# A change to a kernel

A Trainium2 kernel in Tile. Each change is traced through the code before it is run; then its result is given, and at the end why.

## The inputs

From the reference program:

~~~python
D_MODEL = 1024
BATCH = 1
SEQ = 512
DEPTH = 2
HEAD_DIM = 64
A_Q_HEADS = 8
A_KV_HEADS = 2
A_GROUP = A_Q_HEADS // A_KV_HEADS
WINDOW = 128
BLOCK = 128
B_HEADS = 8
A_WIDTH = A_Q_HEADS * HEAD_DIM
A_KV_WIDTH = A_KV_HEADS * HEAD_DIM
B_WIDTH = B_HEADS * HEAD_DIM
ATTN_WIDTH = A_WIDTH + B_WIDTH
ATTN_SPLITS = (A_WIDTH, A_KV_WIDTH, A_KV_WIDTH, B_WIDTH, B_WIDTH, B_WIDTH, B_HEADS, ATTN_WIDTH)
ATTN_IN = sum(ATTN_SPLITS)
REL_BUCKETS = 32
REL_MAX_EXACT = 16
REL_MAX_DIST = 128
LRU_WIDTH = D_MODEL
LRU_BLOCKS = 8
LRU_BLOCK_W = LRU_WIDTH // LRU_BLOCKS
CONV_WIDTH = 4
LRU_C = 8.0
N_ATTN_LAYERS = (DEPTH + 1) // 2
N_LRU_LAYERS = DEPTH // 2
EPS = 1e-6
NSA_HEADS = 8
NSA_GROUPS = 2
NSA_HPG = NSA_HEADS // NSA_GROUPS
CMP_LEN = 32
CMP_STRIDE = 16
CMP_HIDDEN = 256
SEL_BLK = 64
N_SEL = 16
WINDOW_2 = 512
DSA_HEADS = 8
DSA_KV_RANK = 128
IDX_HEADS = 8
IDX_DIM = 64
DSA_TOPK = 256
DIFF_HEADS = 8
DIFF_DIM = 64
D_FF = 4 * D_MODEL
NUM_BUCKETS = 32
MAX_DISTANCE = 128
def setup_inputs(seed=0):
    out = dict(first_inputs(seed))
    for name, value in second_inputs(seed + 1).items():
        if name != "x":
            out[name + "_2"] = value
    return out
def setup_inputs(seed=0):
    import zlib
    import numpy as np
    out = dict(_drawn_inputs(seed))
    spreads = {}
    factors = {'rel_bias': 8.0,
     'norm_g': 6.516,
     'ada_b': 2.855,
     'attn_sinks': 8.0,
     'attn_b_f': 3.394,
     'lru_conv_b': 4.838,
     'lru_b_a': 8.0,
     'lru_b_x': 8.0,
     'ada_b_2': 3.618,
     'nsa_pe_k_2': 8.0,
     'nsa_w1_k_2': 3.467,
     'nsa_w2_k_2': 3.543,
     'dsa_kv_norm_2': 8.0,
     'diff_subln_2': 8.0}
    for name, (base, spread) in spreads.items():
        noise = np.random.default_rng([zlib.crc32(name.encode()), seed]).standard_normal(out[name].shape)
        drawn = base * np.exp(spread * noise) if base else spread * noise
        out[name] = __import__('jax').numpy.asarray(drawn.astype(out[name].dtype))
    for name, factor in factors.items():
        out[name] = (out[name] * factor).astype(out[name].dtype)
    return out
~~~

## The kernel

This version passes the check below. Parts that the changes do not touch are left out, as marked.

~~~python
import math
from contextlib import ExitStack
import numpy as np
import concourse.bass as bass
import concourse.tile as tile
from concourse import mybir
from concourse._compat import with_exitstack
F32 = mybir.dt.float32
F32R = mybir.dt.float32r
AF = mybir.ActivationFunctionType
OP = mybir.AluOpType
AX = mybir.AxisListType
PSUM = bass.MemoryType.PSUM
DRAM = bass.MemoryType.DRAM
D = 1024
S = 512
KC = D // 128
NB = S // 128
# ... lines 19 to 28 left out
    return ((a, a + n),)
def _pair(base, j):
    return _t(base + j * 64, 64) + _t(base + (j + 4) * 64, 64)
def _weave(w, a):
    out, used = [], 0
    for i, x in enumerate(w):
        out.append(x)
        want = -(-(i + 1) * len(a) // len(w))
# ... lines 37 to 42 stand in the diff
    src, b = _ada_src(s)
    return [("c", src, _t(b + j * 128) + _t(b + D + j * 128), (s, j, k)) for j in range(KC) for k in range(2)]
def _ada_row(s):
    src, b = _ada_src(s)
    return [("r", src, _t(b + 2 * D + q * 256, 256), (s, q, k)) for q in range(4) for k in range(2)]
def _w(src, *tiles):
    return [("w", src, t, None) for t in tiles]
def _cols(src, start, n):
    return _w(src, *[_t(start + 128 * i) for i in range(n)])
def _tm(src, *groups):
    return [("t", src, g, k) for g in groups for k in range(2)]
def _out(src, k0, c, scale=None):
    return [("o", src, (k0 + g, half), scale) for half in range(2) for g in range(0, c, 2)]
def _mlp(l, s):
    items, k = [], 0
    for n, c in enumerate(MLP_CHUNKS):
        last = n == len(MLP_CHUNKS) - 1
        items += _cols(f"mlp_w1_2/{l}", 128 * k, c) + _out(f"mlp_w2_2/{l}", k, c, s if last else None)
        k += c
    return items
def _items():
    w = "attn_w_in/0"
    first = sum((_pair(0, j) for j in range(4)), ()) + _t(512, 256)
    c = _ada_cols(0)
    it = []
    for j in range(KC):
        it += c[2 * j:2 * j + 2] + [("k", w, first, j)]
    w0 = _tm(w, _t(2304, 8) + _t(1792, 252), _t(2044, 260)) + _cols(w, 1280, 4) + _cols(w, 768, 4)
# ... lines 71 to 77 stand in the diff
    w2 += _cols(w, 512, 2) + _cols(w, 768, 1) + _cols(w, 1024, 1)
    w2 += [("n", f"nsa_w1_{n}_2/0", (k, 4), 256) for n in "kv" for k in range(0, 16, 4)]
# ... lines 80 to 96 stand in the diff
    if kind == "o":
        return 2 * 512
    if kind == "n":
        return p[1] * extra
    return {"w": KC, "k": 1}.get(kind, KC // 2) * sum(b - a for a, b in p)
ITEMS = _items()
VECS = [("c", 8), ("c2", 8), ("ng", 16), ("adab", 6 * 16), ("cw", 32), ("cb", 8), ("ba", 8), ("bx", 8), ("lam", 8),
        ("fg", 8), ("lng", 32), ("lnb", 32), ("sub", 1), ("pek", 16), ("pev", 16), ("w2k", 128), ("w2v", 128)]
ROWS = [("fg", 1024), ("lng", 4096), ("lnb", 4096), ("gate", 6144), ("sink", 8), ("bf", 8), ("kvn", 128), ("lam", 256)]
# ... lines 106 to 112 left out
VOFF, NV = _offsets(VECS)
# ... lines 114 to 139 left out
def _arrays(i):
    def mat(src):
        name, l = src.split("/")
# ... lines 143 to 145 left out
    for kind, src, p, extra in ITEMS:
        if src == "uk_uv":
            a = np.concatenate([i["dsa_w_uk_2"][0].reshape(128, 512), i["dsa_w_uv_2"][0].reshape(128, 512)], axis=1)
        elif kind == "o":
            m = mat(src)
            if src.startswith(("attn", "ev")):
                m = m[swap]
            k, half = p
            a = m[k * 128:k * 128 + 256, half * 512:half * 512 + 512].reshape(2, 128, 512).transpose(1, 0, 2)
        elif kind == "n":
            a = mat(src)[p[0] * 128:(p[0] + p[1]) * 128].reshape(p[1], 128, extra).transpose(1, 0, 2)
        else:
            m = np.concatenate([mat(src)[:, a:b] for a, b in p], axis=1)
            a = m.reshape(KC, 128, m.shape[1]).transpose(1, 0, 2)
# ... lines 160 to 196 left out
def tile_two_blocks(ctx: ExitStack, tc: tile.TileContext, A: dict, out: bass.AP, dbg=None):
    nc = tc.nc
    V, ACT, G, PE = nc.vector, nc.scalar, nc.gpsimd, nc.tensor
    ctx.enter_context(tc.manual_schedule())
    sb = ctx.enter_context(tc.tile_pool(name="sb", bufs=1))
    pp = ctx.enter_context(tc.tile_pool(name="pp", bufs=1, space=PSUM))
    dr = ctx.enter_context(tc.tile_pool(name="dr", bufs=1, space=DRAM))
    count = [0]
    def tl(shape, tag, bufs=1, dt=F32):
        count[0] += 1
        return sb.tile(shape, dt, tag=tag, bufs=bufs, name=f"{tag}_{count[0]}")
    NPS = {"A": 4, "B": 2, "C": 2}
    def pt_(tag):
        count[0] += 1
        return pp.tile([128, 512], F32, tag=tag, bufs=NPS[tag], name=f"ps{tag}_{count[0]}")
    def buf(k, dt=F32):
        return tl([128, KC, S], f"P{k}", 1, dt)
    def new_h(k):
        return buf(k, F32R), buf(k + 1, F32R)
    def show(name, ap):
        if dbg is not None and name in dbg:
# ... lines 218 to 226 left out
    def vc(name, a=0, n=None):
        o, w = VOFF[name]
        return vec[:, o + a:o + (w if n is None else a + n)]
# ... lines 230 to 243 left out
    def small(n, tag="sm", bufs=8):
        return tl([128, n], f"{tag}{n}", bufs)
    def rsqrt(o, v):
        n = v.shape[-1]
        G.tensor_tensor(o, v, half_neg.to_broadcast([128, n]) if n > 1 else half_neg, OP.pow)
# ... lines 249 to 255 left out
    for it in ITEMS:
# ... lines 257 to 262 left out
    st = {"loaded": 0, "proc": 0, "acc": None, "go": False}
    raw, hl = {}, {}
    ready, released, done = [], set(), [False] * len(ITEMS)
# ... lines 266 to 280 left out
    def split(i):
        w = _width(ITEMS[i])
        kind, src, p, s = ITEMS[i]
# ... lines 284 to 292 left out
    def flush():
        while pend:
            pend.pop(0)()
    def ada(i):
        kind, src, p, (s, j, kh) = ITEMS[i]
# ... lines 298 to 314 left out
        if kind == "c":
            if j == 0:
                ada_col[s] = tl([128, 2, 8], "adac", 4)
            def fin():
                ps = pt_("C")
                for q in range(2):
                    PE.matmul(ps[:, q:q + 1], acc[:, q * 128:q * 128 + 128], ones[:, 0:1], start=True, stop=True)
                V.tensor_copy(ada_col[s][:, :, j], ps[:, 0:2])
        else:
# ... lines 324 to 326 left out
            def fin():
                ps = pt_("C")
                PE.matmul(ps[:, :256], ones, acc, start=True, stop=True)
                g = grow[s][:, j * 256:j * 256 + 256]
                V.scalar_tensor_tensor(g, ps[:, :256], 0.0 if s < 2 else 1.0, g, OP.add, OP.add)
# ... lines 332 to 346 left out
    class Weight:
        def __init__(self, i):
            self.i = i
            w = _width(ITEMS[i])
            if is_w[i]:
                k = {"w": KC, "t": 4, "o": 2, "k": 6}[ITEMS[i][0]]
# ... lines 353 to 357 left out
    def process():
        i = st["proc"]
        load()
        assert st["loaded"] > i and can(i), (i, ITEMS[i])
        if ITEMS[i][0] in "cr":
            ada(i)
            done[i] = True
        else:
            if is_w[i]:
                split(i)
                done[i] = True
            ready.append(i)
        st["proc"] = i + 1
        load()
    def ahead():
        while st["go"] and st["proc"] < len(ITEMS) and len(ready) < LOOK and st["loaded"] > st["proc"] and can(st["proc"]):
            process()
    def get():
        while not ready:
            process()
        w = Weight(ready.pop(0))
        ahead()
        return w
    def rel(w):
        if is_w[w.i]:
            released.add(word[w.i])
        else:
            done[w.i] = True
            load()
        ahead()
    def mm3(ps, lh, ll, rh, rl, start, stop):
        PE.matmul(ps, lh, rh, start=start, stop=False)
        PE.matmul(ps, lh, rl, start=False, stop=False)
        PE.matmul(ps, ll, rh, start=False, stop=stop)
    def fm_k(ps, w, h, k, t0=0, n=S):
        mm3(ps[:, t0:t0 + n], w.h[:, k, :], w.l[:, k, :], h[0][:, k, t0:t0 + n], h[1][:, k, t0:t0 + n], k == 0, k == KC - 1)
    def tm_half(ps, w, n, h, tb, kh):
        t = slice(tb * 128, tb * 128 + 128)
        for k in range(4):
            mm3(ps[:, :n], h[0][:, 4 * kh + k, t], h[1][:, 4 * kh + k, t], w.h[:, k, :n], w.l[:, k, :n],
                k + kh == 0, k + kh == 4)
    late, defer = [], []
    def run_late():
        while late:
            late.pop(0)()
    def run_deferred(n=None):
        for _ in range(len(defer) if n is None else n):
            defer.pop(0)()
    def fm_steps(h, ev):
        box = {}
        def a():
            n = len(defer)
# ... lines 410 to 416 stand in the diff
            rel(box["w"])
            late.append(lambda: ev(box["ps"]))
        return [a, b]
    def tm_steps(h, n, ev):
        box = {}
        def step(tb):
            def f():
                nd = len(defer)
                if tb == 0:
                    box["w"] = [get(), get()]
                ps = pt_("A")
                for kh in range(2):
                    tm_half(ps, box["w"][kh], n, h, tb, kh)
                    if tb == NB - 1:
                        rel(box["w"][kh])
                run_deferred(nd)
                late.append(lambda: ev(tb, ps))
# ... lines 434 to 442 left out
    def copy_to(dst, scale=None):
        def ev(ps):
            if scale is None:
                ACT.copy(dst, ps)
            else:
                ACT.mul(dst, ps, scale)
        return ev
    def rms(src, dst, eps):
        ss, v, rs = small(1), small(1), small(1)
        ACT.activation(dst, src, AF.Square, accum_out=ss)
# ... lines 453 to 468 stand in the diff
                    PE.transpose(ps[:, q * 256 + t * 128:q * 256 + t * 128 + 128],
                                 n[:, 2 * half + t, (2 * b + q) * 128:(2 * b + q) * 128 + 128], ident)
            for q in range(2):
                c = 2 * b + q
                f = tl([128, 512], "h32", 3)
                t = slice(half * 256, half * 256 + 256)
                ACT.activation(f[:, :256], ps[:, q * 256:q * 256 + 256], AF.Identity, bias=bc[:, c:c + 1], scale=sc[:, c:c + 1])
                if q == 0:
                    V.tensor_copy(h[0][:, c, t], f[:, :256])
                else:
                    ACT.copy(h[0][:, c, t], f[:, :256])
                V.tensor_tensor(h[1][:, c, t], f[:, :256], h[0].bitcast(F32)[:, c, t], OP.subtract)
# ... lines 481 to 483 left out
    def mod_cols(s, g, b=None):
        o, _ = VOFF["adab"]
        ab = vec[:, o + 16 * s:o + 16 * s + 16].rearrange("p (a b) -> p a b", a=2)
        t = tl([128, 2, 8], "adat", 2)
        V.tensor_tensor(t, ada_col[s], ab, OP.add)
        sc = tl([128, 2, 8], "modc", 2)
        V.tensor_scalar(sc[:, 1, :], t[:, 1, :], 1.0, None, OP.add)
        if b is None:
            V.tensor_copy(sc[:, 0, :], t[:, 0, :])
        else:
            u = small(8)
            V.tensor_tensor(u, sc[:, 1, :], b, OP.mult)
# ... lines 496 to 540 stand in the diff
        V.tensor_tensor(t, ps, grow[s][:, f], OP.mult)
        if alpha is None:
            V.tensor_tensor(x[:, tb, f], x[:, tb, f], t, OP.add)
        else:
            V.scalar_tensor_tensor(x[:, tb, f], x[:, tb, f], alpha, t, OP.mult, OP.add)
    def out_steps(s, y, k0, alpha):
        box = {}
        def step(half, tb):
            f, t = slice(half * 512, half * 512 + 512), slice(tb * 128, tb * 128 + 128)
            def go():
                if tb == 0:
                    box[half] = [get(), get()]
                ps = pt_("A")
                for k in range(4):
                    w = box[half][k // 2]
                    mm3(ps, y[0][:, k0 + k, t], y[1][:, k0 + k, t], w.h[:, k % 2, :], w.l[:, k % 2, :], k == 0, k == 3)
                    if tb == NB - 1 and k % 2:
                        rel(w)
                late.append(lambda: accumulate(s, tb, f, ps, alpha))
            return go
        return [step(half, tb) for half in range(2) for tb in range(NB)]
    def out_chunk(s, y, c, alpha):
        for half in range(2):
            pss = [pt_("A") for _ in range(NB)]
            for g in range(0, c, 2):
                w = get()
                for tb in range(NB):
                    t = slice(tb * 128, tb * 128 + 128)
                    for k in range(2):
                        mm3(pss[tb], y[0][:, g + k, t], y[1][:, g + k, t], w.h[:, k, :], w.l[:, k, :], g + k == 0, g + k == c - 1)
# ... lines 571 to 593 stand in the diff
        G.dma_start(t, row_ap(name, k * D, D))
        return t
    def affine(g, b):
        for tb in range(NB):
            G.tensor_tensor(x[:, tb, :], x[:, tb, :], g, OP.mult)
            if b is not None:
                G.tensor_tensor(x[:, tb, :], x[:, tb, :], b, OP.add)
    brow = [dr.tile([8, BAND], F32, name="brow0"), dr.tile([16, BL], F32, name="brow1")]
    brep = [dr.tile([8, 128, BAND], F32, name="brep0"), dr.tile([16, 128, BL], F32, name="brep1")]
    def bias_rows():
        oh, bsb = erow[0:33, 0:BAND + BL], erow[0:16, BAND + BL:2 * (BAND + BL)]
        parts = []
        for c0, n, o, w in ((0, 8, 0, BAND), (8, 16, BAND, 512), (8, 16, BAND + 512, BL - 512)):
            ps = pt_("A")
            PE.matmul(ps[:n, :w], tab[:, c0:c0 + n], oh[:, o:o + w], start=True, stop=True)
            parts.append((bsb[:n, o:o + w], ps[:n, :w]))
        def rest():
            for d, ps in parts:
                ACT.copy(d, ps)
            G.dma_start(brow[0], bsb[:8, :BAND])
            G.dma_start(brow[1], bsb[:16, BAND:])
        return rest
    def replicate(k):
        r0, w = brow[k][0:1, :], (BAND, BL)[k]
        G.dma_start(brep[k], bass.AP(tensor=r0.tensor, offset=r0.offset, ap=[[w, 8 + 8 * k], [0, 128], [1, w]]))
    def bias_pair(ha, hb, n=512):
        t = tl([128, 2, 512], "bias", 2)
        for k, h in enumerate((ha, hb)):
            b, w = (brep[0][h], BAND) if h < 8 else (brep[1][h - 8], BL)
            G.dma_start(t[:, k, :n], bass.AP(tensor=b.tensor, offset=b.offset + 127, ap=[[w - 1, 128], [1, n]]))
        return t
    def pipeline(units, fill=(), need=None):
        fill, n = list(fill), len(units)
        total, taken = len(fill), 0
        def pop(upto):
            nonlocal taken
            while taken < min(upto, total):
# ... lines 631 to 651 left out
        while taken < total:
# ... lines 653 to 655 left out
        PE.matmul(ps, q, k, start=True, stop=True)
# ... lines 657 to 665 left out
        ps = pt_("B")
# ... lines 667 to 669 left out
    def unit(segs, pv_blocks, coef=None, before=None, sums=None, finish=None):
# ... lines 671 to 684 left out
        def n_():
# ... lines 686 to 707 left out
    def dense_unit(qbs, q, k, v, before, pvo, coef=None, first=True, last=True, finish=None):
# ... lines 709 to 741 left out
        ps = pt_("B")
# ... lines 743 to 745 left out
        V.scalar_tensor_tensor(col0[:, 1, j:j + 1], ps[:, 1:2], one_b[:, j:j + 1], vc("ng", j, 1), OP.add, OP.mult)
# ... lines 747 to 754 left out
    held = []
# ... lines 756 to 796 left out
        ps = pt_("B")
        for tb in range(NB):
# ... lines 799 to 802 left out
    def ev_f(tb, ps):
        V.tensor_tensor(ftok[:, tb, :], ps[:, 0:8], bfrow, OP.add)
        ACT.copy(bv[:, tb, 0:252], ps[:, 8:260])
# ... lines 806 to 823 left out
    def forget_sums():
        softplus_neg(nlogf.rearrange("p a b -> p (a b)"), ftok.rearrange("p a b -> p (a b)"), 32)
        def sums():
# ... lines 827 to 846 left out
    def stage(j):
        def fin():
            ACT.copy(fa[:, j, :], pvs[j])
        return fin
    units = []
    for j in range(4):
        bt = {}
        def before(z, segs, j=j, bt=bt):
# ... lines 855 to 859 left out
        def sums(segs, m, l, j=j):
# ... lines 861 to 882 left out
    fill.append(forget_sums)
# ... lines 884 to 890 left out
    for j in range(4):
        fbt = {}
        def before(z, segs, j=j, fbt=fbt):
            if not fbt:
                t = tl([128, 2, 512], "bias", 2)
                G.dma_start(t, bass.AP(tensor=frow[0:1, :].tensor, offset=frow[0:1, :].offset + 2 * j * S,
                                       ap=[[0, 128], [S, 2], [1, S]]))
                fbt[0] = t
            for g in segs:
                b, o, n, qb = g["b"], g["o"], g["n"], g["qb"]
                G.tensor_scalar(z[:, b, o:o + n], fbt[0][:, b, :n], 1.0, nftot[:, qb, 2 * j + b:2 * j + b + 1], OP.mult, OP.add)
                G.tensor_tensor(z[:, b, o + n - 128:o + n], z[:, b, o + n - 128:o + n], cm, OP.add)
                g["bias"] = z[:, b, o:o + n]
        for qbs in QGROUPS:
            units.append(dense_unit(qbs, bq[:, j, :], bk[:, j, :], lambda b, kb, j=j: bv[:, kb, 128 * j + 64 * b:128 * j + 64 * b + 64],
# ... lines 906 to 908 left out
    def gated(c):
        def f():
            if not y:
                y.extend(new_h(0))
            t = tl([128, 512], "h32", 3)
# ... lines 914 to 917 left out
    for c in range(KC):
# ... lines 919 to 926 left out
    n1 = tl([128, NB, D], "acc")
    h = new_h(2)
    wax = [tl([128, 8, 128], "pt", 2) for _ in range(2)]
    for k in range(2):
        G.dma_start(wax[k].rearrange("p a b -> p (a b)"), A["lruw"][:, k * 1024:k * 1024 + 1024])
    sp4 = tl([128, 8], "sp4")
    softplus_neg(sp4, vc("lam"), 8)
    V.tensor_scalar(sp4, sp4, -4.0, None, OP.mult)
    hb = tl([128, 16], "hb")
    V.tensor_scalar(hb, vc("ba", 0, 16), 0.5, None, OP.mult)
    L = {}
    def lru_front(c):
        def ev(ps):
            if not L:
                L["hs"], t = buf(0), buf(1)
                L["a"], L["w"] = t[:, 0:4, :], t[:, 4:8, :]
                a = tl([128, NB, D], "acc")
                L["gx"] = a[:, 0:2, :].rearrange("p a b -> p (a b)").rearrange("p (t c) -> p t c", t=4)
# ... lines 945 to 951 stand in the diff
            def rest():
                pr, pi = pt_("B"), pt_("B")
                PE.matmul(pr, wax[0][:, c, :], xc, start=True, stop=True)
                PE.matmul(pi, wax[1][:, c, :], xc, start=True, stop=True)
                rt, t = xp[:, 512:1024], xp[:, 0:512]
                a, w, gx = (L[n][:, c % 4, :] for n in ("a", "w", "gx"))
                ACT.activation(rt, pr, AF.Tanh, bias=hb[:, c:c + 1], scale=0.5)
                it = tl([128, 512], "h32", 3)
                ACT.activation(it, pi, AF.Tanh, bias=hb[:, 8 + c:9 + c], scale=0.5)
                ACT.activation(t, rt, AF.Tanh, bias=sp4[:, c:c + 1], scale=sp4[:, c:c + 1])
                ACT.activation(a, rt, AF.Exp, bias=sp4[:, c:c + 1], scale=sp4[:, c:c + 1])
                V.scalar_tensor_tensor(gx, it, 1.0, xc, OP.add, OP.mult)
                ACT.activation(it, a, AF.Square)
                V.scalar_tensor_tensor(w, it, 1.0, t, OP.add, OP.mult)
            defer.append(rest)
        return ev
    def lru_scan(c4):
        def f():
            for c in range(c4, c4 + 4):
                ACT.activation(L["w"][:, c % 4, :], L["w"][:, c % 4, :], AF.Sqrt, scale=-0.25)
            for c in range(c4, c4 + 4):
# ... lines 973 to 989 stand in the diff
        def ev(ps):
            th = tl([128, 512], "h32", 3)
            ACT.activation(th, ps, AF.Tanh, scale=0.5)
            V.scalar_tensor_tensor(th, th, 1.0, ps, OP.add, OP.mult)
            V.scalar_tensor_tensor(L["hs"][:, c, :], L["hs"][:, c, :], 0.5, th, OP.mult, OP.mult)
        return ev
    for c in range(KC):
        a, b = fm_steps(h, lru_gate(c))
        a()
        if c == 0:
            lru_scan(4)()
        b()
        if c == KC - 1:
            y = new_h(2)
            for k in range(KC - 1):
                split_to(y, k, L["hs"][:, k, :])
        run_late()
    split_to(y, KC - 1, L["hs"][:, KC - 1, :])
    run(out_steps(1, y, 0, None))
    h = new_h(0)
# ... lines 1010 to 1015 left out
    def ev_first(tb, ps):
# ... lines 1017 to 1022 left out
        ACT.activation(gt[:, tb, :], ps[:, 200:224], AF.Tanh, scale=0.5)
        b6, mv, v = small(6), small(2), small(1)
# ... lines 1025 to 1028 left out
        rs = small(1)
        rsqrt(rs, v)
        V.scalar_tensor_tensor(ik2[:, 1, :], ps[:, 72:200], rs, kvn, OP.mult, OP.mult)
        def tr():
            pb = pt_("B")
            for q in range(2):
                PE.transpose(pb[:, q * 128:q * 128 + 128], ik2[:, q, :], ident)
            ACT.copy(ikT[:, tb * 128:tb * 128 + 128], pb[:, 0:128])
            ACT.copy(ckT[:, tb * 128:tb * 128 + 128], pb[:, 128:256])
        defer.append(tr)
    def iq_to(j):
        def ev(ps):
            if not B2:
# ... lines 1042 to 1059 stand in the diff
    nq, dq = fa[:, 0:4, :], fa[:, 4:8, :]
    iq, kh_ = fb[:, 0:4, :], fb[:, 4:8, :]
    V.tensor_scalar(gt, gt, 0.5, 0.5, OP.mult, OP.add)
    fm_group(h, [iq_to(2), iq_to(3)])
    ac = tl([128, NB, D], "acc")
    vh = ac[:, 0:2, :].rearrange("p a b -> p (a b)").rearrange("p (t c) -> p t c", t=NB)
    iscr = ac[:, 2:4, :].rearrange("p a b -> p (a b)")
    isc = {1: iscr[:, 0:256], 2: iscr[:, 256:640], 3: iscr[:, 640:1152]}
    rounds = []
    def top_round(qb, last):
        def f():
            m8 = small(8)
# ... lines 1072 to 1076 left out
    def index_steps():
        def step(qb, jp):
            n = 128 * qb + 128
            def f():
                pss = [pt_("A"), pt_("A")]
                for b in range(2):
                    qk(pss[b][:, :n], iq[halves(b), jp, qb * 128:qb * 128 + 128], ikT[halves(b), 0:n])
                def after():
                    for b in range(2):
                        t = tl([128, 512], "h32", 3)
                        ACT.activation(t[:, :n], pss[b][:, :n], AF.Relu)
# ... lines 1088 to 1092 left out
                    if jp == 3:
                        V.tensor_tensor(isc[qb][:, n - 128:n], isc[qb][:, n - 128:n], cm, OP.subtract)
                        for r in range(TOPK // 8):
                            rounds.append(top_round(qb, r == TOPK // 8 - 1))
                late.append(after)
            return f
        return [step(qb, jp) for qb in (3, 2, 1) for jp in range(4)]
    def top(n):
        for _ in range(min(n, len(rounds))):
            rounds.pop(0)()
    xw = {}
    def ev_window(name):
        def ev(ps):
# ... lines 1106 to 1110 left out
            for g in range(2):
                for a in range(2):
                    src = z[:, g, 16 * a:16 * a + 496].rearrange("p (n r t) -> p r n t", r=8, t=2)[:, :, :, 0]
                    G.tensor_tensor(xw[name][:, 8 * a:8 * a + 8, g, :], src,
                                    vc("pe" + name, 8 * a, 8)[:, :, None].to_broadcast([128, 8, NCMP]), OP.add)
        return ev
    idx = index_steps()
    for k, ev in enumerate((ev_window("k"), ev_window("v"), copy_to(ksT), copy_to(kwT))):
# ... lines 1119 to 1129 left out
    def compress(name):
        pss = [pt_("A"), pt_("A")]
# ... lines 1132 to 1148 left out
        ACT.activation(t, t, AF.Tanh, scale=math.sqrt(2.0 / math.pi))
        if name == "k":
            V.scalar_tensor_tensor(u, t, 1.0, u, OP.add, OP.mult)
            def fin():
                ps = pt_("C")
                for g in range(2):
                    for mt in range(2):
                        PE.matmul(ps[halves(g), 0:NCMP], vc("w2k", 64 * mt, 64), u[:, mt, g * NCMP:g * NCMP + NCMP],
                                  start=mt == 0, stop=mt == 1)
                V.tensor_scalar(kcT[:, 0:NCMP], ps[:, 0:NCMP], 0.5, None, OP.mult)
        else:
# ... lines 1160 to 1165 left out
            def fin():
                ps = pt_("C")
                for g in range(2):
                    for mt in range(2):
                        PE.matmul(ps[:, 64 * g:64 * g + 64], hv[:, mt, g].rearrange("p a b -> p (a b)"), vc("w2v", 64 * mt, 64),
                                  start=mt == 0, stop=mt == 1)
                V.tensor_scalar(vcr.rearrange("p a b -> p (a b)"), ps[:, 0:128], 0.5, None, OP.mult)
# ... lines 1173 to 1191 left out
        ps = pt_("A")
        PE.matmul(ps, ukv[:, jp * 128:jp * 128 + 128], ckT, start=True, stop=True)
        ACT.copy(kh_[:, jp, :], ps)
    for tb in range(NB):
        ps = pt_("A")
# ... lines 1197 to 1203 left out
    def compressed(qb):
        def f():
            t = slice(qb * 128, qb * 128 + 128)
            pss = [pt_("A"), pt_("A")]
# ... lines 1208 to 1210 left out
            def after():
# ... lines 1212 to 1227 left out
                def fin():
                    pb = pt_("B")
                    for b in range(2):
                        PE.transpose(pb[:, b * 128:b * 128 + 128], zt[:, 0, b * 128:b * 128 + 128], ident)
                    ACT.copy(pct[:, :, t], pb[:, 0:256].rearrange("p (a b) -> p a b", a=2))
                defer.append(fin)
            late.append(after)
# ... lines 1235 to 1239 left out
    run_deferred()
    y = []
    def finish_plain(c):
        def fin():
            if not y:
                y.extend(new_h(0))
            ACT.copy(y[0][:, c, :], pvs[c])
            V.tensor_tensor(y[1][:, c, :], pvs[c], y[0].bitcast(F32)[:, c, :], OP.subtract)
        return fin
    pvs.clear()
    units = []
    for hp in range(4):
        before = causal_bias(8 + hp, 12 + hp)
# ... lines 1253 to 1269 left out
        for qbs in QGROUPS:
            units.append(dense_unit(qbs, nq[:, hp, :], ksT, lambda b, kb: vs[:, kb, 64 * b:64 * b + 64], before, pvo, coef(1), qbs == QGROUPS[0], False))
            units.append(dense_unit(qbs, nq[:, hp, :], kwT, lambda b, kb: vw[:, kb, 64 * b:64 * b + 64], before, pvo, coef(2), False, False,
                                    tail(qbs)))
    tops = []
    while rounds:
        tops.append(rounds.pop(0))
    pipeline(units, tops)
    units = []
    for j in range(4):
        bt = {}
        def before(z, segs, j=j, bt=bt):
            if not bt:
                bt[0] = bias_pair(16 + 2 * j, 17 + 2 * j)
            for g in segs:
                b, o, n, qb = g["b"], g["o"], g["n"], g["qb"]
                g["bias"] = bt[0][:, b, 512 - n:512]
                if qb:
                    G.tensor_tensor(z[:, b, o:o + n], g["bias"], isc[qb], OP.add)
                    g["bias"] = z[:, b, o:o + n]
        for qbs in QGROUPS:
            units.append(dense_unit(qbs, dq[:, j, :], kh_[:, j, :], lambda b, kb, j=j: vh[:, kb, 128 * j + 64 * b:128 * j + 64 * b + 64],
                                    before, lambda b, qb, j=j: pv_out(4 + j, b, qb),
                                    finish=finish_plain(4 + j) if qbs == QGROUPS[-1] else None))
# ... lines 1294 to 1303 stand in the diff
                if not F:
                    F.extend(new_h(kf))
                t = tl([128, 512], "h32", 3)
                ACT.activation(t, ps, AF.Relu)
# ... lines 1308 to 1322 stand in the diff
            if not D4:
# ... lines 1324 to 1338 stand in the diff
    ac = tl([128, NB, D], "acc")
    for j in range(4):
        run(tm_steps(h, 256, lambda tb, ps, j=j: (ACT.copy if tb % 2 else V.tensor_copy)(ac[:, tb, 256 * j:256 * j + 256], ps[:, :256])))
    lbuf = tl([128, 512], "h32", 3)
    lrow = lbuf[:, 0:256].rearrange("p (a b) -> p a b", a=4)
    G.dma_start(lrow.rearrange("p a b -> p (a b)"), row_ap("lam", 0, 256))
    lsum = tl([128, 4], "lsum")
    for k in range(2):
        V.scalar_tensor_tensor(lbuf[:, 256 + 64 * k:320 + 64 * k], lrow[:, 2 * k, :], 1.0, lrow[:, 2 * k + 1, :], OP.mult, OP.mult,
                               accum_out=lsum[:, k:k + 1])
# ... lines 1349 to 1353 left out
    V.tensor_scalar(subc, vc("sub"), 1.0 - LAMBDA_INIT, None, OP.mult)
    pvs.clear()
    def diff_unit(hd, qbs, before, split_steps):
        u = {}
        segs = []
        for b in range(2):
            o = 0
            for qb in qbs:
                n = 128 * qb + 128
                segs.append(dict(b=b, o=o, n=n, qb=qb))
# ... lines 1364 to 1368 left out
        def s_():
            u["ps"] = [pt_("A"), pt_("A")]
# ... lines 1371 to 1374 left out
        def m_():
            u["m"], u["l"] = small(2 * m, "sg"), small(2 * m, "sg")
            softmax_front(segs, u["z"], u["ps"], u["m"], u["l"])
        def n_():
            r = small(2 * m, "sg")
# ... lines 1380 to 1382 left out
            for i in range(m):
                c = slice(segs[i]["o"], segs[i]["o"] + segs[i]["n"])
# ... lines 1385 to 1389 left out
        def v_():
            if hd not in pvs:
                pvs[hd] = pt_("C")
# ... lines 1393 to 1397 left out
            if qbs == QGROUPS[0]:
                run_deferred()
            if qbs == QGROUPS[-1]:
                ps = pvs[hd]
                o = tl([128, 512], "h32", 3)
                ss = small(4, "sg")
                for q in range(NB):
                    ACT.activation(o[:, q * 128:q * 128 + 128], ps[:, q * 128:q * 128 + 128], AF.Square, accum_out=ss[:, q:q + 1])
                V.tensor_scalar(ss, ss, 1.0 / 128, 1e-5, OP.mult, OP.add)
                rs = small(4, "sg")
                rsqrt(rs, ss)
                V.tensor_tensor(o.rearrange("p (a b) -> p a b", a=NB), ps.rearrange("p (a b) -> p a b", a=NB),
                                rs[:, :, None].to_broadcast([128, NB, 128]), OP.mult)
                def fin():
                    pb = pt_("B")
                    for q in range(NB):
                        PE.transpose(pb[:, q * 128:q * 128 + 128], o[:, q * 128:q * 128 + 128], ident)
                    ACT.activation(fa[:, hd, :], pb, AF.Identity, scale=subc)
                defer.append(fin)
        u.update(P=p_, S=s_, M=m_, N=n_, T=t_, V=v_)
        return u
    y = []
    def staged(c):
        def f():
            if not y:
                y.extend(new_h(2))
# ... lines 1424 to 1427 left out
        before = causal_bias(8 + 2 * hd, 9 + 2 * hd)
        units += [diff_unit(hd, qbs, before, None) for qbs in QGROUPS]
    fill = []
    for hd in range(2, 8):
        fill += fm_steps(h, qk_to(hd, "q", -0.125)) + fm_steps(h, qk_to(hd, "k", None))
    fill += [staged(c) for c in range(4)] + out_steps(4, y, 0, ALPHA)
    pipeline(units, fill)
    run_deferred()
# ... lines 1436 to 1439 left out
    def last_fin(tb, sums):
# ... lines 1441 to 1443 left out
        nm, ss, v, rs = small(1), small(1), small(1), small(1)
        V.scalar_tensor_tensor(nm, sums[:, 0:1], sums[:, 1:2], mneg, OP.add, OP.mult)
        junk = tl([128, D], "z", 4)
        ACT.activation(junk, xt, AF.Square, bias=nm, accum_out=ss)
        V.scalar_tensor_tensor(xt, xt, nm, last_rows[0], OP.add, OP.mult)
        V.tensor_scalar(v, ss, 1.0 / D, 1e-5, OP.mult, OP.add)
        rsqrt(rs, v)
        for q in range(2):
# ... lines 1452 to 1458 stand in the diff
    nc = bacc.Bacc("TRN2", target_bir_lowering=False, num_devices=1)
    aps = {n: nc.dram_tensor(f"in_{n}", s, F32, kind="ExternalInput").ap() for n, s in shapes.items()}
    o = nc.dram_tensor("out_0", (S, D), F32, kind="ExternalOutput").ap()
    return nc, aps, o
def kernel(**inputs):
    from concourse.bass_utils import run_bass_kernel_spmd
    arrays = {n: np.ascontiguousarray(a) for n, a in _arrays({n: np.asarray(a) for n, a in inputs.items()}).items()}
# ... lines 1466 to 1470 left out
~~~

## The check

Each version is built for the chip and then run in the instruction-level simulator with its race detector on. The run must end, and the outputs must be finite and agree with the reference within bounds. A version can fail by a data race, a semaphore race, a deadlock, NaN or inf, wrong values, a read of memory that it has not written, or a refusal by the build. The simulator fills memory that was never written with NaN and refuses most reads of bytes that still belong to an earlier tile. Tile gives a tile its slot at its first write; tiles of one tag take their slots in the order in which the code first writes them, while other ready work may be reordered; a deadlock over slots is found when the kernel is built. The race detector takes semaphore waits and drains, with what follows from them, as order. Queue order serves between TensorE's matmuls and transposes, except in the row-tile case below; on another engine it does not order a compute instruction's write after an earlier compute instruction's read, whatever the distance. It also counts as data races, when nothing orders them, two engines on one PSUM bank and 32-partition quadrant, reads included; two matmuls from different row tiles of one tiling mode into one bank and quadrant; and two Pool instructions in which different Q7 cores both read or both write the same 16 partitions, the cores being counted from each operand's start partition. A wait on an engine's compute instruction covers its earlier compute instructions. Most reads of SBUF or PSUM bytes last written under another tensor's name are refused, padding included.

## Change 1, to the kernel above

~~~diff
--- before.py
+++ after.py
@@ -37,6 +37,8 @@
         out += a[used:want]
         used = want
     return out + a[used:]
+def _after(n, w, a):
+    return w[:n] + _weave(w[n:], a)
 def _ada_src(s):
     return (f"ada_w/{s}", 0) if s < 2 else (f"ada_w_2/{(s - 2) // 2}", 3 * D * (s % 2))
 def _ada_cols(s):
@@ -71,7 +73,7 @@
     w0 += _w(w, *[_pair(2312, j) for j in range(4)]) + _cols(w, 2824, 4)
     it += _weave(w0, _ada_row(0) + _ada_cols(1) + _ada_cols(2)[:8])
     it += _out("attn_w_out/0", 0, 4) + _out("attn_w_out/0", 4, 4, 0)
-    it += _weave(_cols("lru_w_in/0", 0, 16), _ada_row(1) + _ada_cols(2)[8:])
+    it += _after(4, _cols("lru_w_in/0", 0, 16), _ada_row(1) + _ada_cols(2)[8:])
     it += _out("lru_w_out/0", 0, 4) + _out("lru_w_out/0", 4, 4, 1)
     w = "ev_w_in_2/0"
     w2 = _tm(w, _t(2456, 72) + _t(1816, 128) + _t(1280, 24)) + _cols(w, 1944, 4)
@@ -80,17 +82,17 @@
     w2 += _tm(w, _t(896, 128) + _t(1152, 128))
     w2 += [("n", "uk_uv", (0, 1), 1024)]
     w2 += _w(w, *[_pair(0, j) for j in range(4)]) + _cols(w, 1304, 4)
-    it += _weave(w2, _ada_row(2) + _ada_cols(3))
+    it += _after(4, w2, _ada_row(2) + _ada_cols(3))
     it += _out("ev_w_out_2/0", 0, 4) + _out("ev_w_out_2/0", 4, 4, 2)
     m = _mlp(0, 3)
-    it += _weave(m[:8], _ada_row(3)) + _weave(m[8:-4], _ada_cols(4) + _ada_cols(5)) + m[-4:]
+    it += _after(4, m[:8], _ada_row(3)) + _weave(m[8:-4], _ada_cols(4) + _ada_cols(5)) + m[-4:]
     w = "od_w_in_2/0"
     qk = [[_t(128 * h), _t(1024 + 128 * h)] for h in range(8)]
     w4 = _w(w, *(qk[0] + qk[1])) + _tm(w, *[_t(2048 + 256 * j, 256) for j in range(4)]) + _w(w, *sum(qk[2:], []))
-    it += _weave(w4, _ada_row(4))
+    it += _after(4, w4, _ada_row(4))
     it += _out("od_w_out_2/0", 0, 4) + _out("od_w_out_2/0", 4, 4, 4)
     m = _mlp(1, 5)
-    it += _weave(m[:8], _ada_row(5)) + m[8:]
+    it += _after(4, m[:8], _ada_row(5)) + m[8:]
     return it
 def _width(it):
     kind, src, p, extra = it
@@ -410,7 +412,7 @@
             box["w"], box["ps"] = get(), pt_("A")
             for k in range(4):
                 fm_k(box["ps"], box["w"], h, k)
-            run_deferred(n)
+            run_deferred(min(n, 2))
         def b():
             for k in range(4, KC):
                 fm_k(box["ps"], box["w"], h, k)
@@ -453,16 +455,25 @@
         V.tensor_scalar(v, ss, 1.0 / D, eps, OP.mult, OP.add)
         rsqrt(rs, v)
         V.tensor_scalar(dst, src, rs, None, OP.mult)
+    def std(o, ss, eps):
+        v = small(1)
+        G.tensor_scalar(v, ss, 1.0 / D, eps, OP.mult, OP.add)
+        rsqrt(o, v)
     def layer_norm(src, sums):
-        nm, ss, v, rs = small(1), small(1), small(1), small(1)
+        nm, ss, rs = small(1), small(1), small(1)
         V.scalar_tensor_tensor(nm, sums[:, 0:1], sums[:, 1:2], mneg, OP.add, OP.mult)
         junk = tl([128, D], "z", 4)
         ACT.activation(junk, src, AF.Square, bias=nm, accum_out=ss)
-        V.tensor_scalar(v, ss, 1.0 / D, 1e-5, OP.mult, OP.add)
-        rsqrt(rs, v)
-        V.tensor_scalar(src, src, nm, rs, OP.add, OP.mult)
-    def to_h(half, n, sc, bc, h):
-        for b in range(4):
+        std(rs, ss, 1e-5)
+        return lambda: V.tensor_scalar(src, src, nm, rs, OP.add, OP.mult)
+    def rms_to(dst, src, eps):
+        ss, rs = small(1), small(1)
+        junk = tl([128, D], "z", 4)
+        ACT.activation(junk, src, AF.Square, accum_out=ss)
+        std(rs, ss, eps)
+        return lambda: V.tensor_scalar(dst, src, rs, None, OP.mult)
+    def to_h(half, n, sc, bc, h, bs=range(4)):
+        for b in bs:
             ps = pt_("B")
             for q in range(2):
                 for t in range(2):
@@ -496,45 +507,6 @@
             V.tensor_tensor(sc[:, 0, :], t[:, 0, :], u, OP.add)
         V.tensor_tensor(sc[:, 1, :], sc[:, 1, :], g, OP.mult)
         return sc[:, 1, :], sc[:, 0, :]
-    def opening(s, n, h, g, b, pieces):
-        box = {}
-        def a():
-            flush()
-            box["m"] = mod_cols(s, g, b)
-            to_h(0, n, *box["m"], h)
-        def rest():
-            ws, pss = {}, {}
-            for half in range(2):
-                if half:
-                    to_h(1, n, *box["m"], h)
-                i = 0
-                while i < len(pieces):
-                    if pieces[i][0] == "tm":
-                        n_, e = pieces[i][1]
-                        if half == 0:
-                            ws[i] = [get(), get()]
-                        for tb in (2 * half, 2 * half + 1):
-                            ps = pt_("A")
-                            for kh in range(2):
-                                tm_half(ps, ws[i][kh], n_, h, tb, kh)
-                                if tb == NB - 1:
-                                    rel(ws[i][kh])
-                            e(tb, ps)
-                        i += 1
-                        continue
-                    js = [j for j in (i, i + 1) if j < len(pieces) and pieces[j][0] == "fm"]
-                    if half == 0:
-                        for j in js:
-                            ws[j], pss[j] = get(), pt_("A")
-                    for k in range(KC):
-                        for j in js:
-                            fm_k(pss[j], ws[j], h, k, half * 256, 256)
-                    if half:
-                        for j in js:
-                            rel(ws[j])
-                            pieces[j][1](pss[j])
-                    i += len(js)
-        return a, rest
     def accumulate(s, tb, f, ps, alpha):
         flush()
         t = tl([128, 512], "h32", 3)
@@ -571,23 +543,87 @@
                 rel(w)
             for tb in range(NB):
                 accumulate(s, tb, slice(half * 512, half * 512 + 512), pss[tb], alpha)
-    def out_last(y, k0, fin, mid=None):
+    def last_product(ws, y, k0, tb, half, sums, free):
+        f, t = slice(half * 512, half * 512 + 512), slice(tb * 128, tb * 128 + 128)
+        ps = pt_("A")
+        for k in range(4):
+            w = ws[2 * half + k // 2]
+            mm3(ps, y[0][:, k0 + k, t], y[1][:, k0 + k, t], w.h[:, k % 2, :], w.l[:, k % 2, :], k == 0, k == 3)
+            if free and k % 2:
+                rel(w)
+        V.tensor_tensor_reduce(x[:, tb, f], ps, x[:, tb, f], scale=1.0, scalar=0.0, op0=OP.add, op1=OP.add,
+                               accum_out=sums[:, half:half + 1])
+    def boundary(y, k0, norm, s, n, g, b, h, pieces):
+        flush()
+        m = mod_cols(s, g, b)
+        ws = [get() for _ in range(4)]
+        st["go"] = False
+        sums = [small(2) for _ in range(NB)]
+        after = {}
+        def prod(tb, half):
+            last_product(ws, y, k0, tb, half, sums[tb], tb == NB - 1)
+            if half:
+                after[tb] = norm(tb, sums[tb])
+        def prep(k):
+            while len(ready) < k:
+                process()
+        prod(0, 0)
+        prod(0, 1)
+        prod(1, 0)
+        after[0]()
+        prod(1, 1)
+        prod(2, 0)
+        after[1]()
+        prod(3, 0)
+        to_h(0, n, *m, h, (0, 1))
+        prep(1)
+        prod(2, 1)
+        to_h(0, n, *m, h, (2, 3))
+        prep(2)
+        after[2]()
+        prod(3, 1)
+        groups, i = [], 0
+        while i < len(pieces):
+            c = 1 if pieces[i][0] == "tm" else 2
+            groups.append((pieces[i][0], pieces[i:i + c]))
+            i += c
+        wss, pss = [], {}
+        for q, (kind, ps_) in enumerate(groups):
+            wss.append([get(), get()])
+            if q == 0:
+                prep(1)
+                after[3]()
+                prep(2)
+            group_half(kind, wss[q], pss.setdefault(q, []), [e for _, e in ps_], h, 0)
+            to_h(1, n, *m, h, (2 * q, 2 * q + 1))
+        st["go"] = True
+        for q, (kind, ps_) in enumerate(groups):
+            group_half(kind, wss[q], pss[q], [e for _, e in ps_], h, 1)
+    def group_half(kind, ws, pss, evs, h, half):
+        if kind == "tm":
+            n_, e = evs[0]
+            for tb in (2 * half, 2 * half + 1):
+                ps = pt_("A")
+                for kh in range(2):
+                    tm_half(ps, ws[kh], n_, h, tb, kh)
+                    if tb == NB - 1:
+                        rel(ws[kh])
+                e(tb, ps)
+            return
+        if not half:
+            pss += [pt_("A") for _ in ws]
+        for j, w in enumerate(ws):
+            for k in range(KC):
+                fm_k(pss[j], w, h, k, half * 256, 256)
+            if half:
+                rel(w)
+                evs[j](pss[j])
+    def out_last(y, k0, fin):
         ws = [get() for _ in range(4)]
         for tb in range(NB):
-            t = slice(tb * 128, tb * 128 + 128)
             sums = small(2)
             for half in range(2):
-                f = slice(half * 512, half * 512 + 512)
-                ps = pt_("A")
-                for k in range(4):
-                    w = ws[2 * half + k // 2]
-                    mm3(ps, y[0][:, k0 + k, t], y[1][:, k0 + k, t], w.h[:, k % 2, :], w.l[:, k % 2, :], k == 0, k == 3)
-                    if tb == NB - 1 and k % 2:
-                        rel(w)
-                V.tensor_tensor_reduce(x[:, tb, f], ps, x[:, tb, f], scale=1.0, scalar=0.0, op0=OP.add, op1=OP.add,
-                                       accum_out=sums[:, half:half + 1])
-                if tb == NB - 1 and half == 0 and mid is not None:
-                    mid()
+                last_product(ws, y, k0, tb, half, sums, tb == NB - 1)
             fin(tb, sums)
     def row(name, k):
         t = tl([128, D], "bias", 2)
@@ -945,7 +981,7 @@
             xp = tl([128, D], "z", 4)
             V.memset(xp[:, 0:3], 0.0)
             ACT.copy(xp[:, 3:515], ps)
-            xc = tl([128, 512], "h32", 3)
+            xc = L["hs"][:, c, :]
             V.tensor_scalar(xc, xp[:, 3:515], vc("cw", 24 + c, 1), vc("cb", c, 1), OP.mult, OP.add)
             for j in range(3):
                 V.scalar_tensor_tensor(xc, xp[:, j:j + 512], vc("cw", 8 * j + c, 1), xc, OP.mult, OP.add)
@@ -973,17 +1009,14 @@
                 V.tensor_tensor(L["gx"][:, c % 4, :], L["gx"][:, c % 4, :], L["w"][:, c % 4, :], OP.mult)
                 V.tensor_tensor_scan(L["hs"][:, c, :], L["a"][:, c % 4, :], L["gx"][:, c % 4, :], 0.0, OP.mult, OP.add)
         return f
-    op_a, op_b = opening(1, n1, h, vc("ng", 8, 8), None, [("fm", lru_front(0)), ("fm", lru_front(1))])
-    def fin(tb, sums):
-        rms(x[:, tb, :], n1[:, tb, :], 1e-6)
-    out_last(y, 4, fin, op_a)
-    op_b()
+    boundary(y, 4, lambda tb, sums: rms_to(n1[:, tb, :], x[:, tb, :], 1e-6), 1, n1, vc("ng", 8, 8), None, h,
+             [("fm", lru_front(c)) for c in range(4)])
     show("x1", x.rearrange("p a b -> p (a b)"))
-    for c in range(2, KC):
+    for c in range(4, KC):
+        if c == 6:
+            lru_scan(0)()
         a, b = fm_steps(h, lru_front(c))
         a()
-        if c == 4:
-            lru_scan(0)()
         b()
         run_late()
     def lru_gate(c):
@@ -1042,18 +1075,8 @@
                 B2["fa"], B2["fb"] = buf(2), buf(3)
             ACT.copy(B2["fb"][:, j, :], ps)
         return ev
-    op_a, op_b = opening(2, x, h, vc("fg"), None, [("tm", (224, ev_first)), ("fm", iq_to(0)), ("fm", iq_to(1))])
-    def fin(tb, sums):
-        rms_in_place(tb)
-    def rms_in_place(tb):
-        ss, v, rs = small(1), small(1), small(1)
-        junk = tl([128, D], "z", 4)
-        ACT.activation(junk, x[:, tb, :], AF.Square, accum_out=ss)
-        V.tensor_scalar(v, ss, 1.0 / D, 1e-6, OP.mult, OP.add)
-        rsqrt(rs, v)
-        V.tensor_scalar(x[:, tb, :], x[:, tb, :], rs, None, OP.mult)
-    out_last(y, 4, fin, op_a)
-    op_b()
+    boundary(y, 4, lambda tb, sums: rms_to(x[:, tb, :], x[:, tb, :], 1e-6), 2, x, vc("fg"), None, h,
+             [("tm", (224, ev_first)), ("fm", iq_to(0)), ("fm", iq_to(1))])
     affine(row("fg", 0), None)
     show("x3", x.rearrange("p a b -> p (a b)"))
     fa, fb = B2["fa"], B2["fb"]
@@ -1294,10 +1317,10 @@
     pipeline(units, out_steps(2, y, 0, ALPHA))
     show("y2h", y[0].bitcast(F32).rearrange("p a b -> p (a b)"))
     def ln_fin(tb, sums):
-        layer_norm(x[:, tb, :], sums)
+        return layer_norm(x[:, tb, :], sums)
     def ln_cols(k):
         return vc("lng", 8 * k, 8), vc("lnb", 8 * k, 8)
-    def mlp(s, k, kh, kf, y, fin, nxt):
+    def mlp(s, k, kh, kf, y):
         h, F = new_h(kh), []
         def ev_f(c):
             def ev(ps):
@@ -1308,15 +1331,13 @@
                 V.tensor_tensor(t, t, t, OP.mult)
                 split_to(F, c, t)
             return ev
-        op_a, op_b = opening(s, x, h, *ln_cols(k), [("fm", ev_f(c)) for c in range(4)])
-        out_last(y, 4, ln_fin, op_a)
-        op_b()
+        boundary(y, 4, ln_fin, s, x, *ln_cols(k), h, [("fm", ev_f(c)) for c in range(4)])
         affine(row("lng", k), row("lnb", k))
         for n, c in enumerate(MLP_CHUNKS):
             fm_group(h, [ev_f(t) for t in range(4 if n == 0 else 0, c)])
             if n < len(MLP_CHUNKS) - 1:
                 out_chunk(s, F, c, ALPHA if n == 0 else None)
-        out_last(F, 0, fin, nxt)
+        return F
     D4 = {}
     def qk_to(c, which, scale):
         def ev(ps):
@@ -1324,15 +1345,10 @@
                 D4["q"], D4["k"] = buf(0), buf(1)
             copy_to(D4[which][:, c, :], scale)(ps)
         return ev
-    h4 = {}
-    def op4_a():
-        h4["h"] = new_h(2)
-        h4["a"], h4["b"] = opening(4, x, h4["h"], *ln_cols(1), [("fm", qk_to(0, "q", -0.125)), ("fm", qk_to(0, "k", None)),
-                                                                ("fm", qk_to(1, "q", -0.125)), ("fm", qk_to(1, "k", None))])
-        h4["a"]()
-    mlp(3, 0, 2, 0, y, ln_fin, op4_a)
-    h = h4["h"]
-    h4["b"]()
+    y = mlp(3, 0, 2, 0, y)
+    h = new_h(2)
+    boundary(y, 0, ln_fin, 4, x, *ln_cols(1), h, [("fm", qk_to(0, "q", -0.125)), ("fm", qk_to(0, "k", None)),
+                                                  ("fm", qk_to(1, "q", -0.125)), ("fm", qk_to(1, "k", None))])
     affine(row("lng", 1), row("lnb", 1))
     show("x5", x.rearrange("p a b -> p (a b)"))
     fa, fb = D4["q"], D4["k"]
@@ -1452,7 +1468,8 @@
             f = slice(q * 512, q * 512 + 512)
             V.scalar_tensor_tensor(xt[:, f], xt[:, f], rs, last_rows[1][:, f], OP.mult, OP.add)
             nc.sync.dma_start(out[tb * 128:tb * 128 + 128, f], xt[:, f])
-    mlp(5, 2, 0, 2, y, last_fin, None)
+    y = mlp(5, 2, 0, 2, y)
+    out_last(y, 0, last_fin)
 _OUT = (1, S, D)
 def _build(shapes):
     import concourse.bacc as bacc
~~~

### Trace

1. Hunks in order.
- `_after(n, w, a)` puts the first 4 weights of five groups ahead of the ada items.
- `run_deferred(min(n, 2))` in `fm_steps`.
- `std` moves variance scaling to Pool (tag `sm1`). `layer_norm` and `rms_to` return a closure. `to_h` takes a list `bs`.
- `opening` goes. `last_product`, `boundary` and `group_half` come (PSUM tags A and B, weight words, `sm1`, `sm2`, `z`).
- `xc` moves from tag `h32` to `L["hs"][:, c, :]`, tag `P0`.
- `lru_scan(0)` moves from c == 4 to c == 6.
- Layers 1 to 5 call `boundary`. `mlp` returns `F`, and the last product is `out_last(y, 0, last_fin)`.

2. Item order. Does what `boundary` gets match `ITEMS`? It gets four "o" items, then four more. `_out(src, 4, 4, s)` gives (half 0, g 0), (0, 2), (1, 0), (1, 2), and `ws[2 * half + k // 2]` picks the same. After them come: LRU, 4 columns; layer 2, `_tm` of one group = 2 "t" items, then 2 columns, as the pieces ("tm", fm, fm) need; MLP, 4 columns; od, `qk[0] + qk[1]` = q0, k0, q1, k1, matching the pieces. With `_after(4, …)` no ada item stands among them, so each `process()` in `prep` adds one entry to `ready`.

3. Is `ada_col[s]` complete at `mod_cols`, now run before the four gets? For s = 1, 2, 3, 5 the first four "o" items of the output come after the weave that holds the columns, so fetching them has processed it. For s = 4 the weave is `_weave(m[8:-4], _ada_cols(4) + _ada_cols(5))`. `_weave` puts the last ada items after its last weight, and these may be unprocessed. They belong to s = 5; columns of s = 4 lie in the first half. `flush()` stands before `mod_cols`, so pended `fin` calls are emitted. The s = 5 remainder is flushed at latest by the next `boundary`.

4. Can `assert ... can(i)` fire in `prep`? The body of `can` is left out. Name the held words n..n+3. `prod(3, 0)` runs with `free` true and releases ws[0] at k = 1, ws[1] at k = 3. Only then do `prep(1)` and `prep(2)` take n+4 and n+5: four live. `prod(3, 1)` releases n+2 and n+3. After two gets, the second `prep(1)`/`prep(2)` takes n+6 and n+7: four live again. The removed `opening` also held four words (`ws[0..3]` through half 0), so four is no new demand. If `ahead` had filled `ready` earlier, `prep` does nothing.

5. Order of normalisation. `after[0]` and `after[1]` come before `to_h(0, …, (0, 1))`, which reads n rows 0 and 1. `after[2]` follows `prod(2, 1)`, where it was made, and `after[3]` follows `prod(3, 1)`; both precede the first `to_h(1, …)`. With two groups, `(2q, 2q+1)` covers b = 0..3. Half 0 of a group reads only h columns 0..255, all written by the two `to_h(0)` calls. Half 1 starts after both groups' `to_h(1)`. Every read has its writer.

6. `sm1` slots (8). A `layer_norm` uses nm, ss, v, rs: four. Tiles of tb = 0 and 1 fill eight. tb = 2 is reached after `after[0]()` and `after[1]()`, so their last readers are written; tb = 3 needs four of the eight slots, and `after[2]` is already out. `sums` takes 4 of 8 `sm2`. In layer 2 `mv` takes 4 more of `sm2`. No slot waits on an instruction written later.

7. PSUM. Each `prod` takes one A bank, drained by `tensor_tensor_reduce` at once. Four fm pieces take 2 + 2 = 4 of 4 A banks and hold them to half 1, where nothing else asks for A. With the tm group first, half 0 uses two banks that `e` reads, fm takes two, and half 1 of tm two more. Columns 0..255 end their group (k = 7) before `k == 0` starts columns 256..511 in that bank; the Trainium skill says the start flag clears bits, not data, so the first half survives. Two groups in two banks do not disturb each other.

8. `L["hs"]` as scratch. `if not L` allocates it before `xc`. Tag `P0` is held by y[0], last read in `prod(3, 1)`, and the first write is in `group_half(…, 1)`. The four steps of the convolution write all 512 columns of row c: first a `tensor_scalar`, then three in-place updates. The matmul operands stay F32. `gx` lives in tag `acc` after n1; its first write is in `rest`, after the last `to_h(1)`.

9. LRU by hand. After `boundary`, `defer` holds rests 0..3, and four `z` tiles are live: exactly four. c = 4: `a()` runs 0 and 1, then `lru_front(4)` takes a freed `z`. c = 5: n = 3, runs 2 and 3; rest 4 stays, then ev 5 adds rest 5. c = 6: `lru_scan(0)` comes first, with rests 0..3 emitted, and rests 4 and 5 not yet; they would overwrite a/w/gx rows 0 and 1. Then `a()` runs 4 and 5. c = 7 runs 6. Gate c = 0: `a()` runs rest 7, then `lru_scan(4)`. The scan of c = 0..3 overwrites `hs` rows 0..3 after the matmuls and `gx` product that read them; Tile orders those accesses from their histories.

10. Other users of the limit of 2. `ev_first` leaves four `tr` calls. Next is `fm_group(h, [iq_to(2), iq_to(3)])`, whose body is left out; if built of `fm_steps`, two runs empty all four before `ikT` is read. `opening` also left four pending, so the tiles they hold suffice. In the od pipeline, `v_` still calls `run_deferred()` in full, so `h32` is not held longer.

11. Buffers at the other boundaries. mlp(3): y in P0/P1, h in P2/P3, `F` in P0/P1 first written in half 1, after y's last read. Layer 4: y = F, h = `new_h(2)` over the MLP's finished h; `D4` takes P0/P1 in half 1. mlp(5) mirrors it. All last readers are written before the new first writer.

12. Operands of `std`: Pool reads [128, 1] SBUF tiles, not PSUM, at start partition 0 both ways, so each core stays on its own 16 partitions. `G.tensor_scalar` with two immediates is a plain form. `out_last` calls `fin(tb, sums)` for `last_fin`, whose interface is unchanged; `ln_fin` now returns its closure and is used by `boundary` alone.

13. Weighing. No printed line shows a fault. The riskiest new access is `hs` used as convolution scratch with four pending rests; it is closed by `if c == 6: lru_scan(0)()` standing before `a()`, with 2 + 2 rests run at c = 4 and 5. What remains is the unseen bodies of `can` and `fm_group`. The forecast is that it passes.

Verdict before the run: it passes the check (chance of passing: 85 in 100).

### Result

The version passed the check.

## Why change 1 passed

A near version deadlocked:

~~~text
DeadlockException: Deadlock detected!
Tile wraw_624_3357 (needed by I-3358, InstDMACopy from kernel.py::279) is waiting for a slot of tag 'wraw' of pool 'sb' (bufs=3); all of that tag's slots are held by wraw_606_3229, wraw_608_3237, wraw_616_3278.
Tile h32_622_3347 (needed by I-3348, InstTensorScalarPtr from kernel.py::985) is waiting for a slot of tag 'h32' of pool 'sb' (bufs=3); all of that tag's slots are held by h32_613_3245, h32_618_3283, h32_620_3315.
Tile psB_633_3391 (needed by I-3393, InstMatmult from kernel.py::991) is waiting for a slot of tag 'B' of pool 'pp' (bufs=2); all of that tag's slots are held by psB_630_3379, psB_632_3390.
[cut]
~~~

From that version to this one:

~~~diff
--- before.py
+++ after.py
@@ -982,5 +982,5 @@
             V.memset(xp[:, 0:3], 0.0)
             ACT.copy(xp[:, 3:515], ps)
-            xc = tl([128, 512], "h32", 3)
+            xc = L["hs"][:, c, :]
             V.tensor_scalar(xc, xp[:, 3:515], vc("cw", 24 + c, 1), vc("cb", c, 1), OP.mult, OP.add)
             for j in range(3):
@@ -1014,8 +1014,8 @@
     show("x1", x.rearrange("p a b -> p (a b)"))
     for c in range(4, KC):
+        if c == 6:
+            lru_scan(0)()
         a, b = fm_steps(h, lru_front(c))
         a()
-        if c == 4:
-            lru_scan(0)()
         b()
         run_late()
~~~

The tightest place is the four `lru_front` pieces that `boundary` runs. Each `ev` appends its `rest` to `defer`, and every `rest` still reads `xc`. Nothing runs these until `fm_steps` at c = 4, so four `xc` are live together. Tag `h32` has three slots.

The near version kept `xc = tl([128, 512], "h32", 3)`. Its message shows `h32_622_3347` waiting for an InstTensorScalarPtr while `h32_613`, `h32_618` and `h32_620` hold the tag. These are likely the fourth `xc` and the `xc` of pieces 0 to 2. Their last readers are in rests written later. Each rest also takes an `it` from `h32` before it can drain `pi`, which likely explains the wait on tag `B`; the `wraw` wait likely follows too.

Here `xc = L["hs"][:, c, :]` gives each piece its own row and claims no slot. `P0` is free by then, since y[0] is last read in `prod(3, 1)`, and the scan overwrites a row only after that row's rest. Tag `z` has four slots, which exactly fits the four live `xp`. The scan at c = 6 comes after rests 0 to 3 are emitted (two at c = 4, two at c = 5).

The rule, slots by first write in code order, comes from the check's text and the message.

On a chip. No chip run of this version is shown, and a pass in the simulator leaves that open.

The trace in hindsight. No step's conclusion fails, but step 3 makes one false statement, that `_weave` puts the last ada items of `_weave(m[8:-4], _ada_cols(4) + _ada_cols(5))` after its last weight. `want` rounds up, so that happens only with at least as many ada items as weights; here 32 ada items meet 52 weights (32 columns and 32 "o" items, less the 12 cut off), the last ada item stands before the last weight, and no s = 5 remainder is left unprocessed at that `boundary`. Steps 8 and 9 carried the forecast: four pending rests, `hs` rows as scratch, "exactly four" `z` tiles and the scan after rests 0 to 3 all recount correctly. What is missing is the count that the near version failed: four `xc` against three `h32` slots. Step 1 saw the tag move, but no later step said what the move avoids, so the main risk was closed only by implication. Step 4 rested on the unseen `can` and step 10 on the unseen `fm_group`; the pass settles both for the check in the simulator.

To carry over. When a change lets more deferred closures pile up before they are run, count every tag that each closure still reads or will claim against its `bufs`, not only the tag that looks tightest.
